# A change to a kernel

A Trainium2 kernel in raw Bass. Each change is traced through the code before it is run; then its result is given, and at the end why.

## The inputs

From the reference program:

~~~python
D_MODEL = 1024
BATCH = 1
SEQ = 512
DEPTH = 2
A_HEADS = 4
A_HEAD_DIM = 128
D_A = A_HEADS * A_HEAD_DIM
CHUNK = 128
B_GROUPS = 4
D_B = D_MODEL - D_A
B_CONV = 3
D_IN_AB = 2 * D_A + 3 * D_B
D_RNN = D_MODEL
LRU_HEADS = 8
LRU_HEAD_DIM = D_RNN // LRU_HEADS
C_CONV = 4
LRU_C = 8.0
N_GROUPS = 4
EXPERTS_PER_GROUP = 8
N_EXPERTS = N_GROUPS * EXPERTS_PER_GROUP
TOP_K = 2
D_EXPERT = 512
MOE_BLOCK = 128
N_EVEN = (DEPTH + 1) // 2
N_ODD = DEPTH // 2
EPS = 1e-6
CHUNK_2 = 64
Q_BLOCK = 128
NEG = -1e30
FOX_HEADS = 4
FOX_DIM = 64
DIFF_HEADS = 4
DIFF_QK = 64
DIFF_V = 2 * DIFF_QK
MLA_HEADS = 4
MLA_NOPE = 64
MLA_ROPE = 32
MLA_V = 64
MLA_Q_RANK = 256
MLA_KV_RANK = 128
ROPE_THETA = 10000.0
D_FF = 2816
CONV_W = 3
MIX_WIDTH = FOX_HEADS * FOX_DIM + DIFF_HEADS * DIFF_V + MLA_HEADS * MLA_V
IN_COLS = sum(IN_SIZES)
_drawn_inputs = setup_inputs
def setup_inputs(seed=0):
    out = dict(first_inputs(seed))
    for name, value in second_inputs(seed + 1).items():
        if name != "x":
            out[name + "_2"] = value
    return out
def setup_inputs(seed=0):
    import zlib
    import numpy as np
    out = dict(_drawn_inputs(seed))
    spreads = {}
    factors = {'c_b_a': 8.0,
     'c_b_x': 7.112,
     'moe_b_rg': 4.892,
     'diff_norm_g_2': 4.125,
     'q_norm_g_2': 8.0,
     'kv_norm_g_2': 8.0,
     'ln2_g_2': 3.183,
     'conv_b_2': 3.207}
    for name, (base, spread) in spreads.items():
        noise = np.random.default_rng([zlib.crc32(name.encode()), seed]).standard_normal(out[name].shape)
        drawn = base * np.exp(spread * noise) if base else spread * noise
        out[name] = __import__('jax').numpy.asarray(drawn.astype(out[name].dtype))
    for name, factor in factors.items():
        out[name] = (out[name] * factor).astype(out[name].dtype)
    return out
~~~

## The kernel

This version passes the check below. Parts that the changes do not touch are left out, as marked.

~~~python
import math
from contextlib import ExitStack
import numpy as np
import concourse.bass as bass
from concourse import mybir
F32 = mybir.dt.float32
F32R = mybir.dt.float32r
BF16 = mybir.dt.bfloat16
I32 = mybir.dt.int32
ALU = mybir.AluOpType
ACT = mybir.ActivationFunctionType
AX = mybir.AxisListType.X
P = 128
T = 512
NT = T // P
D = 1024
KD = D // P
NE = 32
CAP = 64
EPS = 1e-6
NEG = -1e30
UNIT = 2048
NRAW = 4
NSPLIT = 6
NOVER = T // CAP - 1
LAG = 3
# ... lines 27 to 50 left out
class Engine:
# ... lines 52 to 56 left out
    def now(self):
        return (self.sem, self.n)
    def did(self, ins):
        ins.then_inc(self.sem, 1)
        self.n += 1
        return (self.sem, self.n)
    def wait(self, *tokens):
        for sem, n in tokens:
            if n > self.seen.get(id(sem), 0):
                self.seen[id(sem)] = n
                self.e.wait_ge(sem, n)
class Banks:
    def __init__(self, nc):
        self.t = [nc.alloc_psum_tensor(f"ps{i}", [P, 512], F32) for i in range(8)]
        self.free = [()] * 8
        self.i = 7
    def take(self, pe):
        self.i = (self.i + 1) % 8
        pe.wait(*self.free[self.i])
# ... lines 76 to 78 left out
        self.key, self.parts, self.split, self.pool = key, parts, split, pool
        self.raw = self.width = self.arrived = None
        self.halves, self.slots, self.taken = [], [], ()
class Weights:
    def __init__(self, nc, SP, S, V, G):
        self.SP, self.S, self.V, self.G = SP, S, V, G
        self.raw = [nc.alloc_sbuf_tensor(f"raw{i}", [P, UNIT], F32) for i in range(NRAW)]
        self.hi = [nc.alloc_sbuf_tensor(f"whi{i}", [P, UNIT // 2], F32R) for i in range(NSPLIT)]
        self.lo = [nc.alloc_sbuf_tensor(f"wlo{i}", [P, UNIT // 2], F32R) for i in range(NSPLIT)]
# ... lines 88 to 93 left out
    def add(self, key, parts, split=True, pool=(False, True)):
        self.plan.append(Unit(key, parts, split, pool))
# ... lines 96 to 111 left out
        i, at = self.n_loaded % NRAW, 0
# ... lines 113 to 124 left out
        raw, hi, lo = self.raw[u.raw][:, h * w:h * w + w], self.hi[j][:, 0:w], self.lo[j][:, 0:w]
# ... lines 126 to 148 left out
def build(nc, A, pack, const, out, cap=CAP):
# ... lines 150 to 152 left out
def program(nc, A, pack, const, out):
    PE = Engine(nc, nc.tensor, "pe")
    V = Engine(nc, nc.vector, "dve")
    S = Engine(nc, nc.scalar, "act")
    G = Engine(nc, nc.gpsimd, "pool")
    SP = Engine(nc, nc.sync, "sp")
    banks = Banks(nc)
    W = Weights(nc, SP, S, V, G)
    dve, act, pool, pe = nc.vector, nc.scalar, nc.gpsimd, nc.tensor
    def sb(name, shape, dt=F32):
        return nc.alloc_sbuf_tensor(name, shape, dt)
    X = sb("X", [P, NT, D])
    CT = sb("CT", [P, NCONST])
    PK = sb("PK", [P, NPACK])
    SM = sb("SM", [P, 192])
    XR = sb("XR", [P, 4, 2])
    rbB = sb("rbB", [P, 2, 36])
    fgB = sb("fgB", [P, 2, 4])
    dnB = sb("dnB", [P, 2, 128])
    AT = sb("AT", [P, 16])
    sb_cum = sb("sb_cum", [P, 80])
    LS = sb("LS", [P, 4])
    base = (nc.sbuf_base + 63) // 64 * 64
    count = [0]
    def at(off, *dims, dt=F32):
        count[0] += 1
        assert base + 4 * (off + int(np.prod(dims))) <= nc.sbuf_usable_end, (off, dims)
        return nc.alloc_sbuf_tensor_at(f"w{count[0]}_{off}", [P, *dims], dt, offset=base + 4 * off)
    def f32(ap):
        return ap.bitcast(F32)
    HTH = at(0, KD, T, dt=F32R)
    HTL = at(4096, KD, T, dt=F32R)
# ... lines 185 to 191 left out
    def join(*engines):
        for e in (PE, V, S, G):
            e.wait(*(o.now() for o in (PE, V, S, G)))
    ident = cst("ident")
    junk_free = []
    junk = sb("junk", [P, D], BF16)
    s_in = nc.alloc_semaphore("s_in")
    s_x = [nc.alloc_semaphore(f"s_x{c}") for c in range(NT)]
    s_c = nc.alloc_semaphore("s_c")
    for c in range(NT):
        nc.sync.dma_start(X[:, c, :], A["x"][0, P * c:P * c + P]).then_inc(s_x[c], 16)
# ... lines 203 to 205 left out
    smalls = [(fgB[:, :, :], A["fgate_b_2"].partition_broadcast(P)), (dnB[:, :, :], A["diff_norm_g_2"].partition_broadcast(P)),
              (rbB[:, :, 0:4], A["moe_b_rg"].partition_broadcast(P)),
              (rbB[:, :, 4:36], A["moe_b_re"].partition_broadcast(P))]
    for dst, src in smalls:
        nc.scalar.dma_start(dst, src).then_inc(s_in, 16)
# ... lines 211 to 213 left out
    def rstd(src, n, width, scratch_out, at, ready=()):
        for i in range(n):
            S.wait(*ready[i:i + 1])
            if ready:
                S.wait(*junk_free)
            t = S.did(act.activation(scratch_out(i), src(i), ACT.Square, accum_out=SM[:, at + i:at + i + 1]))
            if ready:
                junk_free[:] = [t]
        V.wait(t)
        t = V.did(dve.tensor_scalar(SM[:, at:at + n], SM[:, at:at + n], 1.0 / width, EPS, ALU.mult, ALU.add))
        S.wait(t)
        t = S.did(act.activation(SM[:, at:at + n], SM[:, at:at + n], ACT.Sqrt))
        V.wait(t)
        t = V.did(dve.reciprocal(SM[:, at:at + n], SM[:, at:at + n]))
        V.wait(t)
        return t
    def split_out(hi, lo, bank, gain, t):
        S.wait(t)
        t = S.did(act.activation(hi, bank, ACT.Copy if gain is None else ACT.Identity,
                                 scale=1.0 if gain is None else gain))
        V.wait(t)
        if gain is None:
            return V.did(dve.tensor_tensor(lo, bank, f32(hi), ALU.subtract))
        return V.did(dve.scalar_tensor_tensor(lo, bank, gain, f32(hi), ALU.mult, ALU.subtract))
    def to_features(src, nk, dst, gain, ready, rows=P, lo=None):
        PE.wait(*ready)
        done = []
        for k in range(nk):
            b, bank = banks.take(PE)
            for c in range(NT):
                i = pe.transpose(bank[0:rows, P * c:P * c + P], src(c, k), ident)
            t = PE.did(i)
            g = None if gain is None else gain(k)
            if lo is not None:
                t = split_out(dst(k), lo(k), bank[0:rows, :], g, t)
            elif k % 2:
                V.wait(t)
                if g is None:
                    t = V.did(dve.tensor_copy(dst(k), bank[0:rows, :]))
                else:
                    t = V.did(dve.tensor_scalar(dst(k), bank[0:rows, :], g, None, ALU.mult))
            else:
                S.wait(t)
                t = S.did(act.activation(dst(k), bank[0:rows, :], ACT.Copy if g is None else ACT.Identity,
                                         scale=1.0 if g is None else g))
            banks.free[b] = (t,)
            done.append(t)
        return done
    def hth(k):
        return HTH[:, k, :]
    def htl(k):
        return HTL[:, k, :]
    def norm_features(gain, xn):
# ... lines 267 to 275 stand in the diff
        k0 = 0
        for si, (ui, nk, h) in enumerate(steps):
            if h == 0:
                unit = W.take((key, ui))
            if between and h == 0:
                between(ui)
            PE.wait(*ready[k0:k0 + nk])
            hi, lo, there = unit.halves[h]
            PE.wait(*there)
            hi, lo = (w.rearrange("p (k n) -> p k n", k=nk) for w in (hi, lo))
            end = si == len(steps) - 1
            ts = []
            for o, (b, bank) in zip(outs, bs):
                for k in range(nk):
                    for pi, (wp, ap) in enumerate(((hi, a[0]), (hi, a[1]), (lo, a[0]))):
                        first = si == 0 and k == 0 and pi == 0
                        last = end and k == nk - 1 and pi == 2
                        if feature:
                            ins = pe.matmul(bank[:, :], wp[:, k, P * o:P * o + P], ap(k0 + k), start=first, stop=last)
                        else:
                            ins = pe.matmul(bank[:, 0:width], ap(k0 + k)[:, P * o:P * o + P], wp[:, k, :],
                                            start=first, stop=last)
                if end:
                    ts.append(PE.did(ins))
                    if o == outs[-1]:
                        W.done(unit, h, ts[-1])
            if end:
                for o, (b, bank), t in zip(outs, bs, ts):
                    banks.free[b] = (evac(o, bank, t),)
            else:
                W.done(unit, h, PE.did(ins))
            k0 += nk
    HALF = (4, 4)
    ALL4 = (0, 1, 2, 3)
    H = (hth, htl)
# ... lines 311 to 319 stand in the diff
            x = X[:, c, 512 * n:512 * n + 512]
            x_written[c] = V.did(dve.tensor_tensor(x, bank[:, :], x, ALU.add))
            return x_written[c]
# ... lines 323 to 332 stand in the diff
        V.wait(t)
        t = V.did(dve.tensor_tensor(z, z, src, ALU.min))
        S.wait(t)
        t = S.did(act.activation(z, z, ACT.Exp))
# ... lines 337 to 339 left out
        t = V.did(dve.reciprocal(s, s))
# ... lines 341 to 354 left out
        V.wait(t)
        t = V.did(dve.scalar_tensor_tensor(dst, q, -2.0, z, ALU.mult, ALU.add))
# ... lines 357 to 365 stand in the diff
        GB = at(12288, 4, 512)
        GC = at(14336, 4, 512)
        CV = at(16384, 4, 512)
        YA = at(18432, 4, 512)
        WS = at(20480, 4, 128)
        WT = at(20992, 4, 128)
        lnB = at(21504, 512)[:, :]
        XN = at(12288, 4, 1024)
        s_ws = nc.alloc_semaphore("s_ws")
# ... lines 375 to 405 stand in the diff
        def ev2(m, bank, t):
# ... lines 407 to 415 stand in the diff
            t = V.did(dve.tensor_scalar(y, g, col("b_conv_w", 8 + m), None, ALU.mult))
            for j in (1, 0):
                d = 2 - j
                V.wait(t)
                t = V.did(dve.scalar_tensor_tensor(y[:, d:T], g[:, 0:T - d], col("b_conv_w", 4 * j + m), y[:, d:T],
                                                   ALU.mult, ALU.add))
# ... lines 422 to 428 stand in the diff
            i = pe.transpose(bank[:, P * h:P * h + P], WS[:, h, :], ident)
# ... lines 430 to 436 stand in the diff
                                 start=True, stop=True))
            V.wait(t)
# ... lines 439 to 461 stand in the diff
        hready = norm_features(lambda k: col("norm_mix_g", 8 + k), at(12288, 4, 1024))
        lam = cols("c_lambda", 0, 8)
# ... lines 464 to 469 stand in the diff
            def ev(o, bank, t, s=s):
                m = 4 * s + o
                y, g = XC[:, m, :], XT[:, m % 4, :]
                S.wait(*r_xt[m % 4])
                tb = scopy(g, bank[:, :], t)
                V.wait(tb)
                t = V.did(dve.tensor_scalar(y, g, col("c_conv_w", 24 + m), col("c_conv_b", m), ALU.mult, ALU.add))
                for j in (2, 1, 0):
                    d = 3 - j
                    V.wait(t)
                    t = V.did(dve.scalar_tensor_tensor(y[:, d:T], g[:, 0:T - d], col("c_conv_w", 8 * j + m), y[:, d:T],
                                                       ALU.mult, ALU.add))
                r_xt[m % 4] = (t,)
# ... lines 483 to 545 stand in the diff
        def rows(w, u):
            return [(4, 512, w[512 * u:512 * u + 512].rearrange("(k p) n -> p k n", p=P))]
        for e in range(NE + 1):
            if e < NE:
                for u in range(2):
                    W.add(("g", layer, e, u), rows(wg[e], u), pool=POOL_G[u])
                for u in range(2):
                    W.add(("u", layer, e, u), rows(wu[e], u), pool=POOL_U[u])
# ... lines 554 to 557 left out
    def moe(layer):
        HB = [at(2048 * j, 4, 1024, dt=BF16) for j in range(3)]
        HF = at(8192, 4, 1024)
        HTF = at(12288, KD, T)
# ... lines 562 to 565 left out
        nc.scalar.dma_start(gB[:, :], A["norm_ffn_g"][layer].partition_broadcast(P)).then_inc(s_wr, 16)
        nc.scalar.dma_start(WR[:, :, 0:4], A["moe_w_rg"][layer].rearrange("(k p) n -> p k n", p=P)).then_inc(s_wr, 16)
        nc.scalar.dma_start(WR[:, :, 4:36], A["moe_w_re"][layer].rearrange("(k p) n -> p k n", p=P)).then_inc(s_wr, 16)
        rstd(lambda c: X[:, c, :], NT, D, lambda c: junk[:, :], 0, x_written)
        V.wait((s_wr, 48))
        ths = [V.did(dve.scalar_tensor_tensor(HF[:, c, :], X[:, c, :], SM[:, c:c + 1], gB[:, :], ALU.mult, ALU.mult))
               for c in range(NT)]
        hready = to_features(lambda c, k: HF[:, c, P * k:P * k + P], KD, lambda k: HTF[:, k, :], None, ths)
        for j in range(2):
            for c in range(NT):
                S.wait(ths[c])
                t = S.did(act.activation(HB[j][:, c, :], HF[:, c, :], ACT.Copy))
                V.wait(t, *hready)
                dst = HF if j == 0 else HB[2]
# ... lines 580 to 605 left out
        GC_ = [scs[:, 13, 2:3], scs[:, 14, 2:3]]
        EI = XR[:, 2 * layer, 0:1].bitcast(I32)
        NI = XR[:, 2 * layer + 1, 0:1].bitcast(I32)
        PE.wait((s_wr, 48), *hready)
        b, bank = banks.take(PE)
# ... lines 611 to 624 left out
        banks.free[b] = (t,)
# ... lines 626 to 636 left out
        V.wait(S.did(act.activation(GE, GE, ACT.Exp)))
# ... lines 638 to 650 left out
        V.wait(S.did(act.activation(ed, ed, ACT.Exp)))
# ... lines 652 to 664 left out
        PE.wait(V.now())
        b, bank = banks.take(PE)
# ... lines 667 to 677 left out
        banks.free[b] = (t,)
# ... lines 679 to 685 left out
        ST = [at(17408, 512, dt=F32R), at(17920, 512, dt=F32R)]
        XG = [at(8192, 2, 8, P, dt=F32R), at(10240, 2, 8, P, dt=F32R)]
        YH = [at(12288, 1024, dt=F32R), at(14336, 1024, dt=F32R)]
        YL = [at(13312, 1024, dt=F32R), at(15360, 1024, dt=F32R)]
# ... lines 690 to 694 left out
        YT = [at(22528, 512), at(23040, 512)]
        YF = at(23552, 1024)
        PE.wait(*h_split, V.now())
        S.wait(PE.now(), V.now())
        G.wait(V.now())
        V.wait(V.now(), S.now(), PE.now())
# ... lines 701 to 711 left out
        def gather(p, j, ready):
            u = p % 2
            PE.wait(ready)
# ... lines 715 to 735 left out
        def slots(p, ready):
            u = p % 2
            PE.wait(ready)
# ... lines 739 to 749 left out
            V.wait(ts, *r_gp[u])
# ... lines 751 to 772 left out
        def evacuate(dst, b, bank, t, free):
            S.wait(t, *free)
# ... lines 775 to 798 left out
        def contract(e, ready, between):
            u, h = e % 2, e % 2
            PE.wait(ready)
# ... lines 802 to 817 left out
            for n in range(2):
# ... lines 819 to 821 left out
                V.wait(ta, *r_yf[0])
# ... lines 823 to 827 left out
        def weigh(p, ready, tgate):
            u = p % 2
            S.wait(tgate, *ready, *r_y[u])
            ta = S.did(act.activation(YH[u][:, :], YF[:, :], ACT.Identity, scale=GC_[u]))
            V.wait(ta)
# ... lines 833 to 836 left out
        def combine(t, ready, c):
            PE.wait(*ready)
# ... lines 839 to 859 left out
        PE.wait(V.now())
# ... lines 861 to 871 left out
        picked, tw, gu, ys, sl, xs = {}, {}, {}, {}, {}, {}
# ... lines 873 to 919 left out
        with nc.If(nblocks > 0):
            s_w, s_l = s_loop_w, s_loop
            nc.sync.wait_ge(*PE.now())
            with nc.Fori(0, nblocks):
                n = [0]
                def step(eng, ins):
                    ins.then_inc(s_l, 1)
# ... lines 927 to 1018 left out
    s_loop_w = nc.alloc_semaphore("s_loop_w")
# ... lines 1020 to 1028 stand in the diff
        O = at(8192, 4, 1024)
        XN = at(8192, 4, 1024)
        PBT = at(12288, LAG + 1, 512)
        PB = [PBT[:, j, :] for j in range(LAG + 1)]
# ... lines 1033 to 1062 stand in the diff
        V.wait(S.now())
# ... lines 1064 to 1069 stand in the diff
        raw, _, there = unit.halves[0]
        wq = raw[:, 0:768].rearrange("p (k n) -> p k n", k=2)
# ... lines 1072 to 1074 left out
        for c in range(NT):
            b, bank = banks.take(PE)
            for k in range(2):
                ins = pe.matmul(bank[:, 0:384], CTT[:, k, P * c:P * c + P], wq[:, k, :], start=(k == 0), stop=(k == 1))
# ... lines 1079 to 1091 stand in the diff
                V.did(dve.tensor_tensor(x1, x1, cos[:, c, :], ALU.mult))
                t = V.did(dve.tensor_tensor(x2, x2, cos[:, c, :], ALU.mult))
                V.wait(t)
                V.did(dve.tensor_tensor(x1, x1, a, ALU.subtract))
# ... lines 1096 to 1117 stand in the diff
        turns = [0]
        def scores(m, job):
            qc, q, k, vals, dv, scale, bias, finish = job
            n = P * (qc + 1)
            mx, sm = AT[:, m % 8:m % 8 + 1], AT[:, 8 + m % 8:9 + m % 8]
            if callable(bias):
                bias = bias()
# ... lines 1125 to 1135 left out
        def turn(m, job, t):
# ... lines 1137 to 1141 left out
            for j in range(qc + 1):
                ins = pe.transpose(bank[:, P * j:P * j + P], PB[u][:, P * j:P * j + P], ident)
# ... lines 1144 to 1152 left out
        def values(m, job, tc, tr_):
            qc, q, k, vals, dv, scale, bias, finish = job
# ... lines 1155 to 1157 left out
            for j in range(qc + 1):
                ins = pe.matmul(bank[:, 0:dv], PTB[w_][:, P * j:P * j + P], vals(j), start=(j == 0), stop=(j == qc))
            t = PE.did(ins)
            r_pt[w_] = (t,)
            V.wait(tr_, t)
            banks.free[b] = (finish(bank, AT[:, 8 + m % 8:9 + m % 8]),)
        def to_o(dst):
# ... lines 1165 to 1176 stand in the diff
                    values(*second[m - LAG - 1])
            turns[0] += nj
        mask = cst("mask")
        PE.wait(S.now(), V.now())
        V.wait(PE.now())
        S.wait(PE.now())
        jobs = []
# ... lines 1184 to 1199 stand in the diff
                u = (NT * h + qc) % 4
                def alibi(h=h, fresh=(qc == BLOCKS[0])):
                    w_ = h % 2
                    if fresh:
                        V.wait(V.now())
                        t = V.did(dve.scalar_tensor_tensor(BT[:, w_, :], cst("dist"), -slopes[h], mask, ALU.mult, ALU.add))
                        V.wait(t)
                bias = BT[:, h % 2, 512 - P * (qc + 1):512]
                vals = lambda j, h=h: DV[:, j, P * h:P * h + P]
                o = O[:, qc, 256 + P * h:384 + P * h]
                def f1(bank, sm, u=u):
                    return V.did(dve.tensor_scalar(O1B[:, u, :], bank[:, 0:128], sm, None, ALU.mult))
                def f2(bank, sm, u=u, o=o):
                    V.wait(nlam)
                    t = V.did(dve.tensor_tensor(sm, sm, LS[:, 3:4], ALU.mult))
                    V.wait(t)
                    return V.did(dve.scalar_tensor_tensor(o, bank[:, 0:128], sm, O1B[:, u, :], ALU.mult, ALU.add))
# ... lines 1217 to 1227 stand in the diff
        t = V.did(dve.tensor_tensor(LF, FV[:, :, 256:260], fgB[:, i, :].unsqueeze(1).to_broadcast([P, 4, 4]), ALU.add))
# ... lines 1229 to 1236 stand in the diff
                ins = pe.matmul(bank[:, 4 * c:4 * c + 4], cst("trii") if j == c else cst("ones"), LF[:, j, :],
                                start=(j == 0), stop=(j == c))
# ... lines 1239 to 1244 stand in the diff
            ins = pe.transpose(bank[0:4, P * c:P * c + P], CU[:, c, :], ident)
        V.wait(PE.did(ins))
        t = V.did(dve.tensor_copy(CROW[0:4, :], bank[0:4, :]))
        banks.free[b] = (t,)
        crow = t
        jobs = []
        PE.wait(S.now(), V.now())
        for h in range(4):
            for qc in BLOCKS:
                def fox_bias(h=h, qc=qc):
                    if qc == BLOCKS[0]:
# ... lines 1256 to 1259 left out
                        S.wait(t, S.now())
# ... lines 1261 to 1266 left out
                    tb = S.did(act.activation(BT[:, u, 0:n], NB[:, 0:n], ACT.Identity, bias=CU[:, qc, h:h + 1]))
                    G.wait(tb)
                    tb = G.did(pool.affine_select(out=BT[:, u, n - P:n], in_=BT[:, u, n - P:n], compare_op=ALU.is_ge,
                                                  fill=NEG, base=0, pattern=[[-1, 128]], channel_multiplier=1))
                    V.wait(tb)
                    r_bt[u] = ((V.sem, V.n + 1),)
                    return BT[:, u, 0:n]
                r = 64 * (h % 2)
                jobs.append((qc, FQK[r:r + 64, h // 2, P * qc:P * qc + P], FQK[r:r + 64, 2 + h // 2, :],
# ... lines 1276 to 1306 stand in the diff
        w, wd = A["w_up_2"][i], A["w_down_2"][i]
        for m0, groups in FFN_PARTS:
            m = m0
            for n in groups:
                plan_cols(("fg", i, m), w, P * m, P * n)
                plan_cols(("fu", i, m), w, 2816 + P * m, P * n)
# ... lines 1313 to 1319 left out
    def ffn(i):
# ... lines 1321 to 1324 left out
        XN = at(8192, 4, 1024)
        hready = norm_features(lambda k: col("ln2_g_2", 8 * i + k), XN)
        r_g = [()] * 4
        r_a = ()
        def conv(y, bank, f, t, free):
            S.wait(t, *free)
            t = S.did(act.activation(y, bank[:, :], ACT.Identity, bias=col("conv_b_2", 44 * i + f),
                                     scale=col("conv_w_2", 132 * i + 88 + f)))
# ... lines 1333 to 1338 left out
        for m0, groups in FFN_PARTS:
            m = m0
            aready = []
            for n in groups:
# ... lines 1343 to 1347 left out
                def ev_u(o, bank, t, m=m, m0=m0, r_a=r_a, aready=aready):
                    y = UU[:, o, :]
                    t = tb = conv(y, bank, 22 + m + o, t, r_g[o])
                    V.wait(t, *r_g[o])
                    t = V.did(dve.tensor_tensor(y, y, GG[:, o, :], ALU.mult))
                    S.wait(*r_a)
                    t = split_out(AH[:, m + o - m0, :], AL[:, m + o - m0, :], y, None, t)
                    r_g[o] = (t,)
                    aready.append(t)
                    return tb
# ... lines 1358 to 1366 left out
    def final_norm(g, dst):
# ... lines 1368 to 1370 left out
        nc.scalar.dma_start(gB, A[g].partition_broadcast(P)).then_inc(s_g, 16)
# ... lines 1372 to 1458 left out
~~~

## The check

Each version is built for the chip and then run in the instruction-level simulator with its race detector on. The run must end, and the outputs must be finite and agree with the reference within bounds. A version can fail by a data race, a semaphore race, a deadlock, NaN or inf, wrong values, a read of memory that it has not written, or a refusal by the build. The simulator fills memory that was never written with NaN and refuses most reads of bytes that still belong to an earlier tile.

## Change 1, to the kernel above

~~~diff
--- before.py
+++ after.py
@@ -267,9 +267,9 @@
         rstd(lambda c: X[:, c, :], NT, D, lambda c: junk[:, :], 0, x_written)
         ts = [V.did(dve.tensor_scalar(xn[:, c, :], X[:, c, :], SM[:, c:c + 1], None, ALU.mult)) for c in range(NT)]
         return to_features(lambda c, k: xn[:, c, P * k:P * k + P], KD, hth, gain, ts, lo=htl)
-    def plan_cols(key, w, c0, n):
-        for u in range(2):
-            W.add((key, u), [(4, n, w[512 * u:512 * u + 512, c0:c0 + n].rearrange("(k p) n -> p k n", p=P))])
+    def plan_cols(key, w, c0, n, order=(0, 1)):
+        for j, u in enumerate(order):
+            W.add((key, j), [(4, n, w[512 * u:512 * u + 512, c0:c0 + n].rearrange("(k p) n -> p k n", p=P))])
     def dense(key, ks, outs, width, a, evac, ready, feature=False, between=None):
         bs = [banks.take(PE) for _ in outs]
         steps = [(ui, nk // 2, h) for ui, nk in enumerate(ks) for h in range(2)]
@@ -311,9 +311,9 @@
     def scopy(dst, src, t, func=ACT.Copy, **kw):
         S.wait(t)
         return S.did(act.activation(dst, src, func, **kw))
-    def plan_out(key, w):
+    def plan_out(key, w, order=(0, 1)):
         for n in range(2):
-            plan_cols((key, n), w, 512 * n, 512)
+            plan_cols((key, n), w, 512 * n, 512, order)
     def add_to_x(n):
         def evac(c, bank, t):
             V.wait(t)
@@ -323,10 +323,10 @@
         return evac
     def hush():
         quiet[:] = [V.now(), S.now(), PE.now()]
-    def project_out(key, a, ready):
+    def project_out(key, a, ready, between=None):
         hush()
         for n in range(2):
-            dense((key, n), HALF, ALL4, 512, a, add_to_x(n), ready)
+            dense((key, n), HALF, ALL4, 512, a, add_to_x(n), ready, between=None if n else between)
     def log_sigmoid(dst, src, z, s, q, ready):
         V.wait(*ready)
         t = V.did(dve.tensor_scalar(z, src, -1.0, None, ALU.mult))
@@ -357,9 +357,9 @@
         V.wait(t)
         return t
     def plan_ab():
-        for s in range(5):
+        for s in (2, 3, 4, 1, 0):
             plan_cols(("ab", s), A["ab_w_in"][0], 512 * s, 512)
-        plan_out("abo", A["ab_w_out"][0])
+        plan_out("abo", A["ab_w_out"][0], order=(1, 0))
     def mixer_ab():
         U = at(8192, 4, 512)
         VV = at(10240, 4, 512)
@@ -375,31 +375,6 @@
         nc.scalar.dma_start(WS[:, :, :], A["a_ws"][0].rearrange("h t s -> t h s")).then_inc(s_ws, 16)
         nc.scalar.dma_start(lnB, A["a_ln_g"][0].partition_broadcast(P)).then_inc(s_ws, 16)
         hready = norm_features(lambda k: col("norm_mix_g", k), XN)
-        dense(("ab", 0), HALF, ALL4, 512, H,
-              lambda c, bank, t: scopy(U[:, c, :], bank[:, :], t, ACT.Gelu_apprx_tanh), hready)
-        tv = []
-        def ev(c, bank, t):
-            S.wait(t)
-            t = S.did(act.activation(VV[:, c, :], bank[:, :], ACT.Gelu_apprx_tanh, accum_out=SM[:, 8 + c:9 + c]))
-            tv.append(t)
-            return t
-        dense(("ab", 1), HALF, ALL4, 512, H, ev, hready)
-        V.wait(tv[-1])
-        t = V.did(dve.tensor_scalar(SM[:, 8:12], SM[:, 8:12], 1.0 / 512, None, ALU.mult))
-        V.wait(t)
-        tc = []
-        for c in range(NT):
-            tc.append(V.did(dve.tensor_scalar(VV[:, c, :], VV[:, c, :], SM[:, 8 + c:9 + c], None, ALU.subtract)))
-        S.wait(tc[-1])
-        rstd(lambda c: VV[:, c, :], NT, 512, lambda c: CV[:, c, :], 12)
-        V.wait((s_ws, 32))
-        for c in range(NT):
-            vdone = V.did(dve.scalar_tensor_tensor(VV[:, c, :], VV[:, c, :], SM[:, 12 + c:13 + c], lnB,
-                                                   ALU.mult, ALU.mult))
-        G.wait((s_ws, 32))
-        for h in range(4):
-            tw = G.did(pool.affine_select(out=WS[:, h, :], in_=WS[:, h, :], compare_op=ALU.is_ge, fill=0.0, base=0,
-                                          pattern=[[-1, 128]], channel_multiplier=1))
         dense(("ab", 2), HALF, ALL4, 512, H, lambda m, bank, t: scopy(GB[:, m, :], bank[:, :], t), hready, True)
         dense(("ab", 3), HALF, ALL4, 512, H, lambda m, bank, t: scopy(GC[:, m, :], bank[:, :], t), hready, True)
         tg = S.now()
@@ -407,9 +382,9 @@
             V.wait(t, tg)
             return V.did(dve.tensor_tensor(GC[:, m, :], bank[:, :], GC[:, m, :], ALU.mult))
         dense(("ab", 4), HALF, ALL4, 512, H, ev2, hready, True)
-        projected = PE.now()
-        V.wait(V.now(), S.now())
-        S.wait(projected)
+        V.wait(V.now())
+        YCH = at(12288, 4, 512, dt=F32R)
+        YCL = at(14336, 4, 512, dt=F32R)
         yconv = []
         for m in range(4):
             g, y = GC[:, m, :], CV[:, m, :]
@@ -422,7 +397,11 @@
             V.wait(t)
             t = V.did(dve.tensor_tensor(y, y, GB[:, m, :], ALU.mult))
             V.wait(t)
-            yconv.append(split_out(HTH[:, 4 + m, :], HTL[:, 4 + m, :], y, None, t))
+            yconv.append(split_out(YCH[:, m, :], YCL[:, m, :], y, None, t))
+        G.wait((s_ws, 32))
+        for h in range(4):
+            tw = G.did(pool.affine_select(out=WS[:, h, :], in_=WS[:, h, :], compare_op=ALU.is_ge, fill=0.0, base=0,
+                                          pattern=[[-1, 128]], channel_multiplier=1))
         PE.wait(tw)
         b, bank = banks.take(PE)
         for h in range(4):
@@ -430,7 +409,31 @@
         t = PE.did(i)
         tw = scopy(WT[:, :, :], bank[:, :].rearrange("p (a b) -> p a b", a=4), t)
         banks.free[b] = (tw,)
+        tv = []
+        def ev(c, bank, t):
+            S.wait(t)
+            t = S.did(act.activation(VV[:, c, :], bank[:, :], ACT.Gelu_apprx_tanh, accum_out=SM[:, 8 + c:9 + c]))
+            tv.append(t)
+            return t
+        dense(("ab", 1), HALF, ALL4, 512, H, ev, hready)
+        V.wait(tv[-1])
+        t = V.did(dve.tensor_scalar(SM[:, 8:12], SM[:, 8:12], 1.0 / 512, None, ALU.mult))
+        V.wait(t)
+        tc = []
+        for c in range(NT):
+            tc.append(V.did(dve.tensor_scalar(VV[:, c, :], VV[:, c, :], SM[:, 8 + c:9 + c], None, ALU.subtract)))
+        rstd(lambda c: VV[:, c, :], NT, 512, lambda c: junk[:, 0:512], 12, tc)
+        V.wait((s_ws, 32))
+        for c in range(NT):
+            vdone = V.did(dve.scalar_tensor_tensor(VV[:, c, :], VV[:, c, :], SM[:, 12 + c:13 + c], lnB,
+                                                   ALU.mult, ALU.mult))
+        uready = []
+        def ev_u(c, bank, t):
+            uready.append(scopy(U[:, c, :], bank[:, :], t, ACT.Gelu_apprx_tanh))
+            return uready[-1]
+        dense(("ab", 0), HALF, ALL4, 512, H, ev_u, hready)
         PE.wait(tw, vdone)
+        V.wait(*uready)
         for h in range(4):
             b, bank = banks.take(PE)
             t = PE.did(pe.matmul(bank[:, :].rearrange("p (a b) -> p a b", a=4), WT[:, h, :], VV[:, :, P * h:P * h + P],
@@ -439,23 +442,25 @@
             ty = V.did(dve.scalar_tensor_tensor(YA[:, :, P * h:P * h + P], bank[:, :].rearrange("p (a b) -> p a b", a=4),
                                                 col("a_ws_b", h), U[:, :, P * h:P * h + P], ALU.add, ALU.mult))
             banks.free[b] = (ty,)
-        yt = to_features(lambda c, k: YA[:, c, P * k:P * k + P], 4, hth, None, [ty], lo=htl)
-        project_out("abo", H, yt + yconv)
+        def transposes(ui):
+            if ui == 1:
+                yconv.extend(to_features(lambda c, k: YA[:, c, P * k:P * k + P], 4, hth, None, [ty], lo=htl))
+        project_out("abo", (lambda k: YCH[:, k, :] if k < 4 else hth(k - 4), lambda k: YCL[:, k, :] if k < 4 else htl(k - 4)),
+                    yconv, transposes)
     def plan_lru():
         w = A["c_w_in"][0]
-        for s in range(2):
-            plan_cols(("xr", s), w, 1024 + 512 * s, 512)
+        for key, c0 in ((("xr", 0), 1024), (("xr", 1), 1536), (("gt", 0), 0)):
+            plan_cols(key, w, c0, 512)
         W.add("gates", [(8, 128, A["c_w_a"][0].rearrange("h i j -> i h j")),
                         (8, 128, A["c_w_x"][0].rearrange("h i j -> i h j"))], split=False)
-        for s in range(2):
-            plan_cols(("gt", s), w, 512 * s, 512)
+        plan_cols(("gt", 1), w, 512, 512)
         plan_out("lruo", A["c_w_out"][0])
     def mixer_rglru():
         XC = at(8192, 8, 512)
         RB = at(12288, 8, 512)
         IB = at(16384, 8, 512)
         XT = at(20480, 4, 512)
-        TT = at(22528, 4, 512)
+        GT = [at(22528, 4, 512), XT]
         AA = at(8192, 8, 512)
         YH = at(8192, 8, 512, dt=F32R)
         YL = at(16384, 8, 512, dt=F32R)
@@ -464,6 +469,7 @@
         log_sigmoid(SM[:, 32:40], lam, SM[:, 40:48], SM[:, 48:56], SM[:, 56:64], [])
         t = V.did(dve.tensor_scalar(SM[:, 32:40], SM[:, 32:40], 8.0, None, ALU.mult))
         V.wait(t)
+        lam_ready = V.did(dve.tensor_scalar(SM[:, 80:88], SM[:, 32:40], -1.0, None, ALU.mult))
         r_xt = [()] * 4
         xc_ready = []
         for s in range(2):
@@ -483,63 +489,66 @@
                 xc_ready.append(t)
                 return tb
             dense(("xr", s), HALF, ALL4, 512, H, ev, hready, True)
+        def gelu_part(s):
+            def ev(o, bank, t):
+                S.wait(*(r_xt[o] if s else ()))
+                return scopy(GT[s][:, o, :], bank[:, :], t, ACT.Gelu_apprx_tanh)
+            dense(("gt", s), HALF, ALL4, 512, H, ev, hready, True)
+            return S.now()
+        gelus = [gelu_part(0)]
         unit = W.take("gates")
         raw, _, there = unit.halves[0]
         PE.wait(*there, *xc_ready)
         S.wait(*hready)
         wg_ = raw[:, :].rearrange("p (g h j) -> p g h j", g=2, h=8)
-        for g, dst, bias in ((0, RB, "c_b_a"), (1, IB, "c_b_x")):
-            for h in range(8):
+        gated = []
+        for h in range(8):
+            for g, dst, bias in ((0, RB, "c_b_a"), (1, IB, "c_b_x")):
                 b, bank = banks.take(PE)
                 t = PE.did(pe.matmul(bank[:, :], wg_[:, g, h, :], XC[:, h, :], start=True, stop=True))
                 banks.free[b] = (scopy(dst[:, h, :], bank[:, :], t, ACT.Sigmoid, bias=col(bias, h)),)
+            gated.append(S.now())
         W.done(unit, 0, t)
-        S.wait(t)
-        V.wait(S.now())
-        ta = []
+        ti = []
         for h in range(8):
-            V.did(dve.tensor_tensor(IB[:, h, :], IB[:, h, :], XC[:, h, :], ALU.mult))
-            ta.append(V.did(dve.tensor_scalar(RB[:, h, :], RB[:, h, :], SM[:, 32 + h:33 + h], None, ALU.mult)))
+            G.wait(gated[h], xc_ready[h])
+            ti.append(G.did(pool.tensor_tensor(IB[:, h, :], IB[:, h, :], XC[:, h, :], ALU.mult)))
         tb = []
+        S.wait(lam_ready)
         for h in range(8):
-            S.wait(ta[h])
-            t = S.did(act.activation(AA[:, h, :], RB[:, h, :], ACT.Exp))
+            S.wait(ti[h], gated[h])
+            S.did(act.activation(AA[:, h, :], RB[:, h, :], ACT.Exp, scale=SM[:, 32 + h:33 + h]))
+            t = S.now()
             S.wait(t)
-            tb.append(S.did(act.activation(RB[:, h, :], RB[:, h, :], ACT.Tanh, scale=-1.0)))
-        r_tt = [()] * 4
+            tb.append(S.did(act.activation(RB[:, h, :], RB[:, h, :], ACT.Tanh, scale=SM[:, 80 + h:81 + h])))
+        q = junk[:, :].bitcast(F32)
         scanned = []
         ts = []
+        V.wait(*junk_free)
         for h in range(8):
-            q = TT[:, h % 4, :]
-            if h >= 4:
-                V.wait(ts[h - 4])
-            V.wait(tb[h])
+            V.wait(tb[h], V.now())
             t = V.did(dve.tensor_tensor(q, AA[:, h, :], AA[:, h, :], ALU.mult))
             V.wait(t)
             t = V.did(dve.scalar_tensor_tensor(RB[:, h, :], q, 1.0, RB[:, h, :], ALU.add, ALU.mult))
             S.wait(t)
             ts.append(S.did(act.activation(RB[:, h, :], RB[:, h, :], ACT.Sqrt)))
+        junk_free[:] = [t]
+        yready = []
+        def outputs(s):
+            for o in range(4):
+                m, y = 4 * s + o, GT[s][:, o, :]
+                V.wait(gelus[s], scanned[m])
+                t = V.did(dve.tensor_tensor(y, y, RB[:, m, :], ALU.mult))
+                V.wait(t)
+                yready.append(split_out(YH[:, m, :], YL[:, m, :], y, None, t))
         for h in range(8):
-            V.wait(ts[h])
+            V.wait(ts[h], ti[h])
             t = V.did(dve.tensor_tensor(IB[:, h, :], IB[:, h, :], RB[:, h, :], ALU.mult))
             V.wait(t)
             scanned.append(V.did(dve.tensor_tensor_scan(RB[:, h, :], AA[:, h, :], IB[:, h, :], 0.0, ALU.mult, ALU.add)))
-        r_tt = [scanned[-1]] * 4
-        yready = []
-        for s in range(2):
-            def ev2(o, bank, t, s=s):
-                m = 4 * s + o
-                q = TT[:, o, :]
-                S.wait(r_tt[o])
-                tb = scopy(q, bank[:, :], t, ACT.Gelu_apprx_tanh)
-                V.wait(tb, scanned[m])
-                t = V.did(dve.tensor_tensor(q, q, RB[:, m, :], ALU.mult))
-                V.wait(t)
-                t = split_out(YH[:, m, :], YL[:, m, :], q, None, t)
-                r_tt[o] = t
-                yready.append(t)
-                return tb
-            dense(("gt", s), HALF, ALL4, 512, H, ev2, hready, True)
+        gelus.append(gelu_part(1))
+        outputs(0)
+        outputs(1)
         project_out("lruo", (lambda k: YH[:, k, :], lambda k: YL[:, k, :]), yready)
     def plan_moe(layer):
         wg, wu, wd = A["moe_w_gate"][layer], A["moe_w_up"][layer], A["moe_w_down"][layer]
@@ -1020,9 +1029,10 @@
     def plan_att(i):
         w = A["w_in_2"][i]
         plan_cols(("mla", i), w, 2308, 416)
+        plan_cols(("dq", i), w, 772, 512)
         W.add(("up", i), [(2, 384, A["w_uq_2"][i].rearrange("(k p) n -> p k n", p=P)),
                           (1, 512, A["w_ukv_2"][i].rearrange("(k p) n -> p k n", p=P))], split=False)
-        for key, c0, n in (("dq", 772, 512), ("dk", 1284, 512), ("dv", 1796, 512), ("fv", 512, 260), ("fqk", 0, 512)):
+        for key, c0, n in (("dk", 1284, 512), ("dv", 1796, 512), ("fv", 512, 260), ("fqk", 0, 512)):
             plan_cols((key, i), w, c0, n)
         plan_out(("atto", i), A["w_o_2"][i])
     def attention(i):
@@ -1033,30 +1043,47 @@
         PTT = at(14336, 2, 512)
         PTB = [PTT[:, j, :] for j in range(2)]
         BT = at(15360, 2, 512)
-        CM = at(16384, 4, 416)
-        KV = at(18048, 4, 512)
-        QT = at(20096, 4, 512)
-        KT = at(22144, 4, 512)
-        DQ = at(16384, 4, 512)
-        DK = at(18432, 4, 512)
-        DV = at(20480, 4, 512)
-        O1B = at(22528, 4, 128)
-        FQK = at(16384, 4, 512)
-        FV = at(18432, 4, 260)
-        NB = at(19472, 512)[:, :]
-        CROW = at(19984, 512)
+        VM = O[:, :, 0:256]
+        Q1 = O[:, :, 256:640]
+        K1 = O[:, :, 640:1024].rearrange("p c (h n) -> p c h n", h=4)
+        CTT = at(12288, 3, 512)
+        KR = at(14336, 4, 32)
+        QT = at(16384, 4, 512)
+        KT = at(18432, 4, 512)
+        DQ = at(20480, 4, 512)
+        CM = at(22528, 4, 384)
+        DK = at(22528, 4, 512)
+        DV = at(16384, 4, 512)
+        O1B = at(18432, 4, 128)
+        SQ = at(18944, 16, 128, dt=BF16)
+        FQK = at(20480, 4, 512)
+        FV = at(22528, 4, 260)
+        NB = at(23568, 512)[:, :]
+        CROW = at(24080, 512)
         LQ = at(24192, 4, 64)
         LM = at(24448, 2, 64)
+        tr = at(24576, 2, 16)
         s_lq = nc.alloc_semaphore(f"s_lq{i}")
         S.wait(*quiet)
         for j, nm in enumerate(("lam_q1_2", "lam_k1_2", "lam_q2_2", "lam_k2_2")):
             nc.scalar.dma_start(LQ[:, j, :], A[nm][i].partition_broadcast(P)).then_inc(s_lq, 16)
         hready = norm_features(lambda k: col("ln1_g_2", 8 * i + k), XN)
-        dense(("mla", i), HALF, ALL4, 416, H, lambda c, bank, t: scopy(CM[:, c, :], bank[:, 0:416], t), hready)
-        Q1 = at(8192, 4, 384)
-        K1 = at(9728, 4, 4, 96)
-        tr = at(11264, 4, 64)
-        CTT = at(12288, 3, 512)
+        def cm_evac(c, bank, t):
+            scopy(CM[:, c, :], bank[:, 0:384], t)
+            return scopy(KR[:, c, :], bank[:, 384:416], t)
+        dense(("mla", i), HALF, ALL4, 416, H, cm_evac, hready)
+        V.wait((s_lq, 64))
+        t1 = V.did(dve.tensor_tensor(LM[:, 0, :], LQ[:, 0, :], LQ[:, 1, :], ALU.mult))
+        t1 = V.did(dve.tensor_tensor(LM[:, 1, :], LQ[:, 2, :], LQ[:, 3, :], ALU.mult))
+        V.wait(t1)
+        t1 = V.did(dve.tensor_reduce(LS[:, 0:2], LM[:, :, :], AX, ALU.add))
+        S.wait(t1)
+        t1 = S.did(act.activation(LS[:, 0:2], LS[:, 0:2], ACT.Exp))
+        V.wait(t1)
+        t1 = V.did(dve.tensor_tensor(LS[:, 2:3], LS[:, 1:2], LS[:, 0:1], ALU.subtract))
+        V.wait(t1)
+        lam_init = 0.8 - 0.6 * math.exp(-0.3 * i)
+        nlam = V.did(dve.tensor_scalar(LS[:, 3:4], LS[:, 2:3], -lam_init, None, ALU.add))
         S.wait(S.now())
         rstd(lambda c: CM[:, c, 0:256], NT, 256, lambda c: Q1[:, c, 0:256], 16)
         rstd(lambda c: CM[:, c, 256:384], NT, 128, lambda c: Q1[:, c, 256:384], 20)
@@ -1064,6 +1091,7 @@
         for c in range(NT):
             V.did(dve.tensor_scalar(CM[:, c, 0:256], CM[:, c, 0:256], SM[:, 16 + c:17 + c], None, ALU.mult))
             t = V.did(dve.tensor_scalar(CM[:, c, 256:384], CM[:, c, 256:384], SM[:, 20 + c:21 + c], None, ALU.mult))
+        dense(("dq", i), HALF, ALL4, 512, H, lambda m, bank, t: scopy(DQ[:, m, :], bank[:, :], t), hready, True)
         cready = to_features(lambda c, k: CM[:, c, P * k:P * k + P], 3, lambda k: CTT[:, k, :],
                              lambda k: col("q_norm_g_2", 2 * i + k) if k < 2 else col("kv_norm_g_2", i), [t])
         unit = W.take(("up", i))
@@ -1079,13 +1107,16 @@
             banks.free[b] = (scopy(Q1[:, c, :], bank[:, 0:384], PE.did(ins)),)
             b, bank = banks.take(PE)
             ins = pe.matmul(bank[:, :], CTT[:, 2, P * c:P * c + P], wkv[:, 0, :], start=True, stop=True)
-            banks.free[b] = (scopy(KV[:, c, :], bank[:, :], PE.did(ins)),)
+            t = PE.did(ins)
+            kv = bank[:, :].rearrange("p (h n) -> p h n", h=4)
+            scopy(VM[:, c, :].rearrange("p (h n) -> p h n", h=4), kv[:, :, 64:128], t)
+            banks.free[b] = (scopy(K1[:, c, :, 0:64], kv[:, :, 0:64], t),)
         W.done(unit, 0, PE.now())
         V.wait(S.now())
         for c in range(NT):
             for x1, x2 in [(Q1[:, c, 96 * h + 64:96 * h + 80], Q1[:, c, 96 * h + 80:96 * h + 96]) for h in range(4)] + \
-                    [(CM[:, c, 384:400], CM[:, c, 400:416])]:
-                a, b_ = tr[:, 0, 0:16], tr[:, 1, 0:16]
+                    [(KR[:, c, 0:16], KR[:, c, 16:32])]:
+                a, b_ = tr[:, 0, :], tr[:, 1, :]
                 V.did(dve.tensor_tensor(a, x2, sin[:, c, :], ALU.mult))
                 t = V.did(dve.tensor_tensor(b_, x1, sin[:, c, :], ALU.mult))
                 V.wait(t)
@@ -1096,22 +1127,11 @@
                 t = V.did(dve.tensor_tensor(x2, x2, b_, ALU.add))
                 V.wait(t)
         for h in range(4):
-            t = V.did(dve.tensor_copy(K1[:, :, h, 0:64], KV[:, :, P * h:P * h + 64]))
-            t = V.did(dve.tensor_copy(K1[:, :, h, 64:96], CM[:, :, 384:416]))
+            t = V.did(dve.tensor_copy(K1[:, :, h, 64:96], KR[:, :, :]))
+        S.wait(nlam)
+        dense(("dk", i), HALF, ALL4, 512, H, lambda m, bank, t: scopy(DK[:, m, :], bank[:, :], t), hready, True)
         to_features(lambda c, h: Q1[:, c, 96 * h:96 * h + 96], 4, lambda h: QT[0:96, h, :], None, [t], rows=96)
         to_features(lambda c, h: K1[:, c, h, :], 4, lambda h: KT[0:96, h, :], None, [t], rows=96)
-        V.wait((s_lq, 64))
-        t1 = V.did(dve.tensor_tensor(LM[:, 0, :], LQ[:, 0, :], LQ[:, 1, :], ALU.mult))
-        t1 = V.did(dve.tensor_tensor(LM[:, 1, :], LQ[:, 2, :], LQ[:, 3, :], ALU.mult))
-        V.wait(t1)
-        t1 = V.did(dve.tensor_reduce(LS[:, 0:2], LM[:, :, :], AX, ALU.add))
-        S.wait(t1)
-        t1 = S.did(act.activation(LS[:, 0:2], LS[:, 0:2], ACT.Exp))
-        V.wait(t1)
-        t1 = V.did(dve.tensor_tensor(LS[:, 2:3], LS[:, 1:2], LS[:, 0:1], ALU.subtract))
-        V.wait(t1)
-        lam_init = 0.8 - 0.6 * math.exp(-0.3 * i)
-        nlam = V.did(dve.tensor_scalar(LS[:, 3:4], LS[:, 2:3], -lam_init, None, ALU.add))
         r_p = [()] * (LAG + 1)
         r_pt = [(), ()]
         r_bt = [(), ()]
@@ -1165,12 +1185,14 @@
             def finish(bank, sm):
                 return V.did(dve.tensor_scalar(dst, bank[:, 0:64], sm, None, ALU.mult))
             return finish
-        def run(jobs):
+        def run(jobs, meanwhile=None):
             nj, m0 = len(jobs), turns[0]
             first, second = [], []
             for m in range(nj + LAG + 1):
                 if m < nj:
                     first.append(scores(m0 + m, jobs[m]))
+                if m == LAG - 1 and meanwhile:
+                    meanwhile()
                 if LAG <= m < nj + LAG:
                     second.append(turn(*first[m - LAG]))
                 if m > LAG:
@@ -1184,16 +1206,12 @@
         for h in range(4):
             for qc in BLOCKS:
                 jobs.append((qc, QT[0:96, h, P * qc:P * qc + P], KT[0:96, h, :],
-                             lambda j, h=h: KV[:, j, P * h + 64:P * h + 128], 64, 96 ** -0.5,
+                             lambda j, h=h: VM[:, j, 64 * h:64 * h + 64], 64, 96 ** -0.5,
                              mask[:, 512 - P * (qc + 1):512], to_o(O[:, qc, 768 + 64 * h:832 + 64 * h])))
         run(jobs)
         S.wait(PE.now())
         V.wait(PE.now())
-        for key, dst in (("dq", DQ), ("dk", DK)):
-            dense((key, i), HALF, ALL4, 512, H, lambda m, bank, t, dst=dst: scopy(dst[:, m, :], bank[:, :], t), hready, True)
-        dense(("dv", i), HALF, ALL4, 512, H, lambda c, bank, t: scopy(DV[:, c, :], bank[:, :], t), hready)
         jobs = []
-        PE.wait(S.now(), V.now())
         slopes = [2.0 ** (-2.0 * (h + 1)) for h in range(4)]
         for h in range(4):
             for qc in BLOCKS:
@@ -1217,11 +1235,32 @@
                 b1 = (lambda bias=bias, alibi=alibi: (alibi(), bias)[1])
                 jobs.append((qc, DQ[0:64, h, P * qc:P * qc + P], DK[0:64, h, :], vals, 128, 0.125, b1, f1))
                 jobs.append((qc, DQ[64:128, h, P * qc:P * qc + P], DK[64:128, h, :], vals, 128, 0.125, bias, f2))
-        run(jobs)
-        S.wait(PE.now())
-        V.wait(PE.now())
+        def values_of_diff():
+            dense(("dv", i), HALF, ALL4, 512, H, lambda c, bank, t: scopy(DV[:, c, :], bank[:, :], t), hready)
+            PE.wait(S.now())
+        run(jobs, values_of_diff)
+        S.wait(V.now())
+        for c in range(NT):
+            for h in range(4):
+                t = S.did(act.activation(SQ[:, 4 * c + h, :], O[:, c, 256 + P * h:384 + P * h], ACT.Square,
+                                         accum_out=SM[:, 64 + 4 * c + h:65 + 4 * c + h]))
+        a = SM[:, 64:80]
+        V.wait(t)
+        t = V.did(dve.tensor_scalar(a, a, 1.0 / 128, EPS, ALU.mult, ALU.add))
+        S.wait(t)
+        t = S.did(act.activation(a, a, ACT.Sqrt))
+        V.wait(t)
+        t = V.did(dve.reciprocal(a, a))
+        V.wait(t)
+        for c in range(NT):
+            for h in range(4):
+                o = O[:, c, 256 + P * h:384 + P * h]
+                t = V.did(dve.scalar_tensor_tensor(o, o, SM[:, 64 + 4 * c + h:65 + 4 * c + h], dnB[:, i, :],
+                                                   ALU.mult, ALU.mult))
+        V.wait(t)
+        for c in range(NT):
+            diff_done = V.did(dve.tensor_scalar(O[:, c, 256:768], O[:, c, 256:768], 1.0 - lam_init, None, ALU.mult))
         dense(("fv", i), HALF, ALL4, 260, H, lambda c, bank, t: scopy(FV[:, c, :], bank[:, 0:260], t), hready)
-        dense(("fqk", i), HALF, ALL4, 512, H, lambda m, bank, t: scopy(FQK[:, m, :], bank[:, :], t), hready, True)
         LF = sb_cum[:, 0:16].rearrange("p (c h) -> p c h", c=4)
         CU = sb_cum[:, 16:32].rearrange("p (c h) -> p c h", c=4)
         V.wait(S.now())
@@ -1229,8 +1268,9 @@
         V.wait(t)
         z = [sb_cum[:, 32 + 16 * j:48 + 16 * j] for j in range(3)]
         t = log_sigmoid(sb_cum[:, 16:32], sb_cum[:, 0:16], z[0], z[1], z[2], [t])
-        t = V.did(dve.tensor_copy(sb_cum[:, 0:16], sb_cum[:, 16:32]))
-        PE.wait(t)
+        tlf = V.did(dve.tensor_copy(sb_cum[:, 0:16], sb_cum[:, 16:32]))
+        dense(("fqk", i), HALF, ALL4, 512, H, lambda m, bank, t: scopy(FQK[:, m, :], bank[:, :], t), hready, True)
+        PE.wait(tlf)
         b, bank = banks.take(PE)
         for c in range(NT):
             for j in range(c + 1):
@@ -1239,6 +1279,13 @@
         V.wait(PE.did(ins))
         t = V.did(dve.tensor_copy(sb_cum[:, 16:32], bank[:, 0:16]))
         banks.free[b] = (t,)
+        oready = [()] * KD
+        def features_of_o(ks):
+            for k, t in zip(ks, to_features(lambda c, j: O[:, c, P * ks[j]:P * ks[j] + P], len(ks),
+                                            lambda j: HTH[:, ks[j], :], None, [diff_done, V.now()],
+                                            lo=lambda j: HTL[:, ks[j], :])):
+                oready[k] = t
+        features_of_o((6, 7, 2, 3))
         PE.wait(t)
         b, bank = banks.take(PE)
         for c in range(NT):
@@ -1276,31 +1323,8 @@
                              lambda j, h=h: FV[:, j, 64 * h:64 * h + 64], 64, 0.125, fox_bias,
                              to_o(O[:, qc, 64 * h:64 * h + 64])))
         r_bt[0] = r_bt[1] = (V.now(),)
-        run(jobs)
-        V.wait(V.now())
-        S.wait(V.now())
-        sq = at(12288, 16, 128)
-        for c in range(NT):
-            for h in range(4):
-                t = S.did(act.activation(sq[:, 4 * c + h, :], O[:, c, 256 + P * h:384 + P * h], ACT.Square,
-                                         accum_out=SM[:, 64 + 4 * c + h:65 + 4 * c + h]))
-        a = SM[:, 64:80]
-        V.wait(t)
-        t = V.did(dve.tensor_scalar(a, a, 1.0 / 128, EPS, ALU.mult, ALU.add))
-        S.wait(t)
-        t = S.did(act.activation(a, a, ACT.Sqrt))
-        V.wait(t)
-        t = V.did(dve.reciprocal(a, a))
-        V.wait(t)
-        for c in range(NT):
-            for h in range(4):
-                o = O[:, c, 256 + P * h:384 + P * h]
-                t = V.did(dve.scalar_tensor_tensor(o, o, SM[:, 64 + 4 * c + h:65 + 4 * c + h], dnB[:, i, :],
-                                                   ALU.mult, ALU.mult))
-        V.wait(t)
-        for c in range(NT):
-            t = V.did(dve.tensor_scalar(O[:, c, 256:768], O[:, c, 256:768], 1.0 - lam_init, None, ALU.mult))
-        oready = to_features(lambda c, k: O[:, c, P * k:P * k + P], KD, hth, None, [t], lo=htl)
+        run(jobs, lambda: features_of_o((4, 5)))
+        features_of_o((0, 1))
         project_out(("atto", i), H, oready)
     FFN_PARTS = ((0, (4, 4, 4)), (12, (4, 4, 2)))
     def plan_ffn(i):
~~~

### Trace

**1. Hunks.**
- `plan_cols`/`plan_out`: gain `order`, which permutes the K halves of a weight.
- `project_out`: gains `between`.
- `plan_ab`/`mixer_ab`: projections run 2, 3, 4, 1, 0. The conv result goes to `YCH`/`YCL` at 12288/14336. `rstd` scratch becomes `junk`, and the YA transposes move inside the output projection.
- `plan_lru`/`mixer_rglru`: `gt 0` precedes the gates, `GT` replaces `TT`, the IB product moves to Pool, lambda becomes an activation scale, and `q` is `junk` as fp32.
- `plan_att`/`attention`: new map (VM, Q1, K1 inside O; KR, CM, DK, SQ, tr). `dq`, `dk`, `dv`, the diff norm and O's features all move.
- `run`: gains `meanwhile`.

**2. Weight order.** Do takes match the plan?
- AB plans 2, 3, 4, 1, 0, then abo; the dense calls run 2, 3, 4, 1, 0, abo.
- LRU plans xr0, xr1, gt0, gates, gt1, lruo, and the code takes exactly those.
- Attention plans mla, dq, up, dk, dv, fv, fqk, atto. `dv` is taken inside the diff `run`, before `fv`. All match.

With `order=(1, 0)`, unit ("abo", n), 0 carries rows 512..1023, which are the conv features. The lambda gives `YCH` for k < 4 and `hth(k - 4)` after, so the contraction is the same sum.

**3. `between` in dense.** Steps are (0,2,0), (0,2,1), (1,2,0), (1,2,1). The first two wait `ready[0:2]` and `ready[2:4]`, all conv tokens. At ui=1, h=0, `between(1)` extends the same list object before `PE.wait(*ready[k0:k0 + nk])` with k0=4. The second column half gets `None` and eight tokens. Dense holds four of the eight rotating banks with open sums; the transposes take the other four. No open group is touched.

**4. YCH over GB, YCL over GC.** Each is 2048 words: 12288–14336 and 14336–16384.
- Trip m=0: V multiplies `y` by `GB[:, 0, :]` and waits t. `split_out` then has S wait t and write `YCH[:, 0, :]`, the GB row already consumed. V writes the GC row last, after its conv reads were waited.
- - m=3 is the same three rows along, and rows do not cross.
- The dropped `S.now()` wait covered GB, but `tg = S.now()` follows both GB and GC copies, and `V.wait(t, tg)` sits in `ev2`.
- XN shares 12288–16384; S writes GB only after a PE token later than the XN transposes.
- The removed `S.wait(projected)` protected HTH, which conv no longer writes. The later HTH writes wait on PE transposes issued after the `ab 0` matmuls, and matmuls complete in order.

**5. Gating side.** `tc` tokens reach `S.wait(*ready[i:i + 1])`; `lnB` has `(s_ws, 32)`; `U` has `V.wait(*uready)`; the gating matmul has `PE.wait(tw, vdone)`, where `tw` is the WT copy. Closed.

**6. `hush` before later reads.** YA, YCH and YCL are now read after `quiet` is taken. Could the next stage's DMA hit them? `HTF` occupies 12288–16384 in moe and is written only after X is complete. The old `lruo` already read 16384–20480 during projection, which contains YA at 18432. The exact addresses of `gB` and `WR` are left out.

**7. RG-LRU, trip h=0.**
- S writes RB[0], then IB[0]; `gated[0]` covers both.
- Pool waits `gated[0]` and `xc_ready[0]`, then multiplies SBUF operands, legal for it.
- S waits `ti[0]` before Exp writes AA[0] over XC[0]. PE's reads of XC[0] precede `gated[0]`.
- Exp has its own token waited before Tanh overwrites RB[0].
- Scales: 32+h and its negative at 80+h, both ordered by `S.wait(lam_ready)`. The algebra matches the old tanh with scale -1.

`q` is one buffer: `V.wait(tb[h], V.now())` closes reuse at h=1 through 7. `V.wait(*junk_free)` orders S's last junk write first, and `junk_free[:] = [t]` holds the final V reader for the next norm.

**8. Is junk separate memory?** `junk` is [P, 1024] bf16, 2048 bytes, so the fp32 view is 512 wide and fits `q`. It is allocated by `sb` after `base` was computed; whether the builder places it clear of the workspace depends on allocator behaviour and lines not printed. Previously junk was live only at norms; now it is written while HTH and XC are live. The printed lines show a distinct named allocation, so no overlap is established; this remains a risk.

**9. GT.** `GT[1]` is XT; `S.wait(*(r_xt[o] if s else ()))` waits the last conv reader. In `outputs`, `V.wait(gelus[s], scanned[m])` orders y and RB. YH[m] replaces AA[m] and YL[m] replaces IB[m], both last read by the scan of m.

**10. Attention map.** Words: CM 22528–24064, LQ 24192–24448, LM 24448–24576, DK 22528–24576, tr 24576–24608, CROW 24080–24592.
- DK covers LQ and LM: `S.wait(nlam)` precedes DK's copies, and nlam follows every LM read. CM's PE reads precede the dk matmuls.
- Growth past 24576 is 128 bytes; the SBUF total cannot be formed, as NCONST and NPACK are not printed.
- CTT under PB, KR under PTT: the triple of waits on PE, V and S before the MLA jobs covers both.
- Q1, K1, VM inside O: MLA results go to columns 768..1023, over K1, whose transposes are done by `V.wait(PE.now())`. Diff writes 256..767, while VM (0..255) stays until fox.
- Head values: `kv[:, :, 64:128]` goes to VM column 64h, matching the job's slice.

**11. `meanwhile`.** LAG=3, so it fires at m=2, after three `scores`. The first `values` is at m=4. DV is copied at m=2 with `PE.wait(S.now())`. DV covers QT, whose readers were waited by `S.wait(PE.now())`. DQ and DK were waited by PE before the MLA jobs. The fox token `V.n + 1` in `fox_bias` is issued inside `scores`, so work inserted after `scores` cannot take that count. The inner `scores` body is partly left out.

**12. Diff norm and output features.** `S.wait(V.now())` follows all finishes. SQ occupies 1024 words as bf16, 18944–19968, below DQ. FV overwrites DK only after PE tokens. `features_of_o((6, 7, 2, 3))` overwrites HTH after fqk's matmuls; (4, 5) needs `diff_done`; (0, 1) follows `run` with `V.now()`. The loop's `t` is local to the function, so `PE.wait(t)` still names the CU copy. `oready` fills all eight indices.

**13. Weighing.** No printed access lacks an order, and operands stay legal. The riskiest access is `q` on `junk` while HTH and AA are live: `V.wait(tb[h], V.now())` and `junk_free` close its ordering, and its separateness rests on the allocation. Should that fail, the likely form is a race or wrong values. The forecast is a pass.

Verdict before the run: it passes the check (chance of passing: 73 in 100).

### Result

The version failed with a data race.

~~~text
RaceCondition: Single-core race (core 0)
WRITE(junk) without proper synchronization with prior op READ(w1_0_49) which is PE instruction #423, but this WRITE is only synchronized with PE instructions through #420.
Prior Instruction I-878 :  PE Matmult out=[dt.float32@ps1_set:[[512, 128], [1, 512]]] in=[dt.float32r@wlo4_set:[[1024, 128], [1, 512]], dt.float32r@w1_0_49_set:[[4096, 128], [1, 128]]] start_tensor_calc=False stop_tensor_calc=False tile_size=(128, 128) tile_position=(0, 0) 
Current Instruction I-850 : ACT Activation wait:S[s_act]>=4 out=[dt.bfloat16@junk_set:[[1024, 128], [1, 512]], dt.float32@SM_set+12:[[192, 128], [1, 1]]] in=[dt.float32@w4_10240_68_set:[[2048, 128], [1, 512]], 0, 1, 0] func=ActivationFunctionType.Square  update:S[s_act]++1
~~~

## Trying a fix

The writer is the AB `rstd`: Square from VV at 10240 into `junk[:, 0:512]`. The reader uses HTH, `w1_0_49`. `junk` is allocated by `sb` after `base` is taken, and `at` reserves nothing, so its 2048 bytes very likely lie over HTH's row 0; step 8 left that open. PE count: 32 transposes, four projections of 96 matmuls, four WS transposes make 420. #423 is the third matmul of `ab 0`, `lo` against `hth(0)`, which `tc` does not order. The change's `junk` scratch set this off; a wait that kept the Square ahead of `ab 0` would still destroy HTH. The same slip is `q` on `junk`, before `gt 1` reads HTH. Both need storage dead at that point: CV after the conv split, and XT before `gelu_part(1)`. Moving `junk` would cost unprinted space.

~~~diff
--- before.py
+++ after.py
@@ -423,5 +423,5 @@
         for c in range(NT):
             tc.append(V.did(dve.tensor_scalar(VV[:, c, :], VV[:, c, :], SM[:, 8 + c:9 + c], None, ALU.subtract)))
-        rstd(lambda c: VV[:, c, :], NT, 512, lambda c: junk[:, 0:512], 12, tc)
+        rstd(lambda c: VV[:, c, :], NT, 512, lambda c: CV[:, c, :], 12, tc)
         V.wait((s_ws, 32))
         for c in range(NT):
@@ -522,8 +522,7 @@
             S.wait(t)
             tb.append(S.did(act.activation(RB[:, h, :], RB[:, h, :], ACT.Tanh, scale=SM[:, 80 + h:81 + h])))
-        q = junk[:, :].bitcast(F32)
+        q = XT[:, 0, :]
         scanned = []
         ts = []
-        V.wait(*junk_free)
         for h in range(8):
             V.wait(tb[h], V.now())
@@ -533,5 +532,4 @@
             S.wait(t)
             ts.append(S.did(act.activation(RB[:, h, :], RB[:, h, :], ACT.Sqrt)))
-        junk_free[:] = [t]
         yready = []
         def outputs(s):
~~~

`tc` follows every V read of CV, so its scratch writes are ordered. `V.wait(tb[h], V.now())` follows the conv reads of XT, and `S.wait(t)` before each Sqrt orders the last read of `q` before `gelu_part(1)` writes XT. HTH stays whole and no space is added. The remaining risk is a second fault in the attention rearrangement, where the body of `scores` and the space total are not printed; that is the lesser chance. Chance of passing: 77 in 100.

The patched version passed the check.

The patched version passed the whole check, which confirms CV and XT as scratch; no run tested the CV hunk or the `q` hunks alone, and it was not run on a chip. It cures the fault, adds no order, and gives up only the change's use of `junk` at these two places. `junk` still lies on HTH's first row: allocating it before `base` would mend that for any later use, at the price of 2048 bytes.

## Why change 1 failed

The rule comes from the printed code: `at(off, ...)` places tensors from a `base` read once and reserves nothing, so the next `sb` starts where `HTH = at(0, KD, T, dt=F32R)` starts, up to 64-byte rounding. Lines 185 to 191, between `HTH` and `junk`, are left out; the reported clash of `junk` with the first 128 columns of `w1_0_49` shows that `junk` does lie there. A chip would be harmed too: the bytes are shared, the Trainium skill's overview calls unsynced concurrent access to one memory a real hazard, and a Square landing first corrupts the operand. The printed `junk` uses before the change waited for `x_written`, when HTH's row 0 had been read for the last time.

The trace in hindsight. Step 8 met the cause and left it open on a wrong ground: "The printed lines show a distinct named allocation, so no overlap is established". A name was taken for an address. The printed order showed the alias, and its remark about left-out lines was no ground for a pass.

Step 5 closed the new `rstd` on `tc` tokens without asking who else owns the scratch bytes. Step 4's claim that later HTH writes wait on PE transposes holds for the writes that name HTH, but not for this Square.

Step 7 ordered `q` only against other users of `junk`. By the same alias, the `q` write also falls on HTH, which `gelus.append(gelu_part(1))` reads later. No run showed this second clobber. The patched version lacks it, because `q` lies in XT there.

Step 13 named the right buffer and form but the wrong access: it pointed at `q`, while the write that failed is the Square of `rstd` in `mixer_ab`. Its "No printed access lacks an order" is false for that Square, and its claim that `V.wait(tb[h], V.now())` and `junk_free` close the ordering of `q` is false against the HTH reads.

To carry over. When a change uses a scratch buffer at a new time, compute its bytes from the allocation order against a hand-placed `base`. A buffer allocated after `base` is read can lie on the first `at(0, ...)` tensor, and is safe only while the bytes under it hold nothing that is still to be read.
